# A change to a kernel

A Trainium2 kernel in Tile. Each change is traced through the code before it is run; then its result is given, and at the end why.

## The inputs

From the reference program:

~~~python
D_MODEL = 1024
BATCH = 1
SEQ = 512
DEPTH = 2
HEAD_DIM = 64
ROPE_THETA = 10000.0
RMS_EPS = 1e-6
NEG_INF = -1e30
FORCE_SCORE = 1e9
BAND_BLK = 128
DIL_GROUPS = ((128, 1), (512, 4), (2048, 16))
A_GROUPS = len(DIL_GROUPS)
A_HEADS = 4
A_WIDTH = A_GROUPS * A_HEADS * HEAD_DIM
A_OUT = A_HEADS * HEAD_DIM
NSA_HEADS = 8
NSA_KV = 2
NSA_REP = NSA_HEADS // NSA_KV
NSA_Q_WIDTH = NSA_HEADS * HEAD_DIM
NSA_KV_WIDTH = NSA_KV * HEAD_DIM
NSA_BRANCHES = 3
CMP_LEN = 32
CMP_STRIDE = 16
CMP_HID = 256
SEL_LEN = 64
SEL_TOPK = 16
SEL_QBLK = 64
WIN_LEN = 512
D_FF = 2816
CONV_W = 3
N_MOD = 6
IN_SIZES = (A_WIDTH, A_WIDTH, A_WIDTH, NSA_Q_WIDTH,
            NSA_KV_WIDTH, NSA_KV_WIDTH, NSA_KV_WIDTH, NSA_KV_WIDTH, NSA_KV_WIDTH, NSA_KV_WIDTH,
            NSA_HEADS * NSA_BRANCHES, D_MODEL, D_MODEL)
N_IN = sum(IN_SIZES)
kernel_name = 'hybrid_dilated_nsa_convffn_adaln_block'
_drawn_inputs = setup_inputs
def setup_inputs(seed: int = 0) -> dict:
    key = jax.random.key(seed)
    ks = jax.random.split(key, 24)
    f32 = jnp.float32
    D = D_MODEL
    def nrm(k, shape, std):
        return jax.random.normal(k, shape, f32) * std
    return {
        'x': nrm(ks[0], (BATCH, SEQ, D), 1.0),
        'c': nrm(ks[1], (BATCH, D), 1.0),
        'norm1_g': 1.0 + nrm(ks[2], (DEPTH, D), 0.02),
        'norm2_g': 1.0 + nrm(ks[3], (DEPTH, D), 0.02),
        'final_g': 1.0 + nrm(ks[4], (D,), 0.02),
        'w_mod': nrm(ks[5], (DEPTH, D, N_MOD * D), 0.5 * D ** -0.5),
        'b_mod': nrm(ks[6], (DEPTH, N_MOD * D), 0.01),
        'w_in': nrm(ks[7], (DEPTH, D, N_IN), D ** -0.5),
        'cmp_pe_k': nrm(ks[8], (DEPTH, CMP_LEN, HEAD_DIM), 0.1),
        'cmp_pe_v': nrm(ks[9], (DEPTH, CMP_LEN, HEAD_DIM), 0.1),
        'cmp_w1_k': nrm(ks[10], (DEPTH, CMP_LEN * HEAD_DIM, CMP_HID), (CMP_LEN * HEAD_DIM) ** -0.5),
        'cmp_w2_k': nrm(ks[11], (DEPTH, CMP_HID, HEAD_DIM), CMP_HID ** -0.5),
        'cmp_w1_v': nrm(ks[12], (DEPTH, CMP_LEN * HEAD_DIM, CMP_HID), (CMP_LEN * HEAD_DIM) ** -0.5),
        'cmp_w2_v': nrm(ks[13], (DEPTH, CMP_HID, HEAD_DIM), CMP_HID ** -0.5),
        'w_br_a': nrm(ks[14], (DEPTH, A_OUT, D), A_OUT ** -0.5),
        'w_br_b': nrm(ks[15], (DEPTH, NSA_Q_WIDTH, D), NSA_Q_WIDTH ** -0.5),
        'w_out': nrm(ks[16], (DEPTH, D, D), D ** -0.5),
        'w_up': nrm(ks[17], (DEPTH, D, 2 * D_FF), D ** -0.5),
        'conv_w': nrm(ks[18], (DEPTH, CONV_W, 2 * D_FF), 0.5),
        'conv_b': nrm(ks[19], (DEPTH, 2 * D_FF), 0.01),
        'w_down': nrm(ks[20], (DEPTH, D_FF, D), D_FF ** -0.5),
    }
def setup_inputs(seed=0):
    import zlib
    import numpy as np
    out = dict(_drawn_inputs(seed))
    spreads = {}
    factors = {'norm1_g': 8.0,
     'norm2_g': 8.0,
     'final_g': 2.875,
     'b_mod': 6.003,
     'cmp_pe_k': 8.0,
     'cmp_pe_v': 7.875,
     'cmp_w1_k': 4.229,
     'cmp_w2_k': 4.299,
     'conv_b': 8.0}
    for name, (base, spread) in spreads.items():
        noise = np.random.default_rng([zlib.crc32(name.encode()), seed]).standard_normal(out[name].shape)
        drawn = base * np.exp(spread * noise) if base else spread * noise
        out[name] = jnp.asarray(drawn.astype(out[name].dtype))
    for name, factor in factors.items():
        out[name] = (out[name] * factor).astype(out[name].dtype)
    return out
~~~

## The kernel

This version passes the check below. Parts that the changes do not touch are left out, as marked.

~~~python
from contextlib import ExitStack, contextmanager
from itertools import chain, zip_longest
import numpy as np
import concourse.bass as bass
import concourse.tile as tile
from concourse import mybir
from concourse._compat import with_exitstack
F32 = mybir.dt.float32
F32R = mybir.dt.float32r
AF = mybir.ActivationFunctionType
ALU = mybir.AluOpType
AX = mybir.AxisListType
P = 128
S = 512
D = 1024
NB = S // P
KD = D // P
DEPTH = 2
HD = 64
DFF = 2816
NF = DFF // P
NU = 2 * NF
NCMP = 31
NEG = -1e30
EPS = 1e-6
LATER = 0
FIRST_PE = 2
STEP_W = 1
GATE_AT = 10
GATE_STEP = 10
WARM = 256
C_TRI = 0
C_G0 = C_TRI + 512
C_G2 = C_G0 + 256
C_CM = C_G2 + P
C_VAL = C_CM + 4 * 32
C_COSN = C_VAL + 4
C_SINN = C_COSN + 256
C_COSP = C_SINN + 256
C_SINP = C_COSP + 256
C_END = C_SINP + 256
def shape_constants():
    t = np.zeros((P, C_END), np.float32)
    q = np.arange(P)[:, None]
    k = np.arange(P)[None, :]
    tri = np.where(k <= q, 0.0, NEG)
    t[:, C_TRI + 384:C_TRI + 512] = tri
    t[:, C_G0:C_G0 + P] = np.where(k >= q, 0.0, NEG)
    t[:, C_G0 + P:C_G0 + 2 * P] = tri
# ... lines 50 to 60 left out
    sin2 = np.concatenate([-sin, sin], 1)
    for src, nat, per in ((cos2, C_COSN, C_COSP), (sin2, C_SINN, C_SINP)):
        t[:, nat:nat + 256] = src.reshape(NB, P, HD).transpose(1, 0, 2).reshape(P, 256)
        t[:, per:per + 256] = src.reshape(P, NB, HD).reshape(P, 256)
    idn = np.concatenate([np.eye(P), np.ones((P, P))], 1).astype(np.float32)
    return {"consts": t, "idn": idn}
def part(gen, n, context):
    for i in range(n):
        with context():
            next(gen, None)
        if i % 2:
            yield
def together(*gens):
    gens = list(gens)
    while gens:
        for g in list(gens):
            if next(g, gens) is gens:
                gens.remove(g)
class Trunk:
    KEEP = dict(st=3, wh=2, wl=2, h=16, tmp=3)
    SLOTS = {
        "Y": dict(o=8, dq=12, cst=1),
        "AT": dict(a=14, v=4, p=8, pt=4, dk=6, mac=1, mss=3, z32=1, sig=1, sall=2, sw=2, sz=1, stN=1, stP=1,
                   s16=4, hid=1, hidT=1, zv=1, w2=1, vc=1, den=8, nm=8),
        "ME": dict(yy=20, m=16, gate=2, xn=6),
        "FF": dict(act=44, gate=2, wr=16),
        "ST": dict(macc=8, ms=20, prod=8, ws=16),
    }
    WIDE = ("wr", "ms", "macc", "ws")
    PBUFS = dict(mm=4, at=4)
    def __init__(self, ctx, tc, io, dbg=None):
        self.tc, self.nc, self.io, self.dbg = tc, tc.nc, io, dbg or {}
        self.keep = ctx.enter_context(tc.tile_pool(name="keep", bufs=1, side="right"))
        self.ps = ctx.enter_context(tc.tile_pool(name="ps", bufs=1, space=bass.MemoryType.PSUM))
        self.dr = ctx.enter_context(tc.tile_pool(name="dr", bufs=1, space=bass.MemoryType.DRAM))
        self.tags = {}
        self.n = 0
    @contextmanager
    def scope(self, name):
        with self.tc.tile_pool(name=name, bufs=1, side="left", reuse_waits="tile") as pool:
            old = dict(self.tags)
            for tag, n in self.SLOTS[name].items():
                self.tags[tag] = (pool, n // 2 if tag in self.WIDE else n)
            yield
            self.tags = old
    def t(self, tag, shape, dt=F32, bufs=None):
        self.n += 1
        pool, n = self.tags.get(tag, (self.keep, bufs or self.KEEP.get(tag)))
        return pool.tile(shape, dt, tag=tag, name=f"{tag}_{self.n}", bufs=n)
    def pt(self, tag, shape=None):
        self.n += 1
        return self.ps.tile(shape or [P, 512], F32, tag=tag, name=f"p{tag}_{self.n}", bufs=self.PBUFS[tag])
    def dump(self, name, ap):
        if name in self.dbg:
            self.nc.sync.dma_start(self.dbg[name], ap)
    def load_x(self, b, half):
        self.x[b, half] = self.t("h", [P, 512])
        self.nc.sync.dma_start(self.x[b, half], self.xd[b * P:(b + 1) * P, half * 512:half * 512 + 512])
    def setup(self):
        nc, io = self.nc, self.io
        c = self.t("idn", [P, 2 * P], bufs=1)
        crow = self.t("crow", [KD, P], bufs=1)
        nc.sync.dma_start(crow, io["c"].rearrange("l (k p) -> (l k) p", p=P))
        nc.sync.dma_start(c, io["idn"])
        self.ident = c[:, 0:P]
        self.ones = c[:, P:2 * P]
        rows = self.t("st", [P, 3, P])
        nc.sync.dma_start(rows[0:96, 0, :], io["b_mod"].rearrange("l (k p) -> (l k) p", p=P))
        nc.sync.dma_start(rows[96:112, 0, :], io["norm1_g"].rearrange("l (k p) -> (l k) p", p=P))
        nc.sync.dma_start(rows[112:128, 0, :], io["norm2_g"].rearrange("l (k p) -> (l k) p", p=P))
        self.xd = io["x"][0]
        self.x = {}
        for b in range(NB):
            for half in range(2):
                self.load_x(b, half)
        p0 = self.pt("at")
        nc.tensor.transpose(p0[:, 0:KD], crow, self.ident[0:KD, 0:KD])
        cc = self.t("cc", [P, KD], bufs=1)
# ... lines 139 to 145 left out
        nc.vector.memset(self.nhalf, -0.5)
        p1 = self.pt("at")
        nc.tensor.transpose(p1[:, 0:P], rows[:, 0, :], self.ident)
        vc = self.t("veccol", [P, P], bufs=1)
        nc.vector.tensor_copy(vc, p1[:, 0:P])
        self.bmc = lambda l, g, k, n: vc[:, l * 48 + g * KD + k:l * 48 + g * KD + k + n]
        self.ngc = lambda l, which, k, n: vc[:, 96 + 16 * which + 8 * l + k:96 + 16 * which + 8 * l + k + n]
    def setup_late(self):
        nc, io = self.nc, self.io
# ... lines 155 to 168 left out
        cols = self.t("cols", [P, 128 + 352], bufs=1)
        p1 = self.pt("at")
        nc.tensor.transpose(p1[:, 0:64], rows[0:64, 0, :], self.ident[0:64, 0:64])
        nc.tensor.transpose(p1[:, 64:128], rows[0:64, 1, :], self.ident[0:64, 0:64])
        p2 = self.pt("at")
        nc.tensor.transpose(p2[:, 0:128], rows[:, 2, :], self.ident)
        nc.tensor.transpose(p2[:, 128:256], rows[:, 3, :], self.ident)
        nc.tensor.transpose(p2[:, 256:352], rows[0:96, 4, :], self.ident[0:96, 0:96])
        nc.vector.tensor_copy(cols[:, 0:128], p1[:, 0:128])
        nc.vector.tensor_copy(cols[:, 128:480], p2[:, 0:352])
        self.pec = lambda s, l: cols[:, off["cmp_pe_" + s] + 16 * l:off["cmp_pe_" + s] + 16 * l + 16]
        self.pesw = lambda s, l: cols[:, 64 + off["cmp_pe_" + s] + 16 * l:64 + off["cmp_pe_" + s] + 16 * l + 16]
        self.cwc = lambda l, w, k: cols[:, 128 + (l * 3 + w) * NU + k:128 + (l * 3 + w) * NU + k + 1]
        self.cbc = lambda l, k: cols[:, 128 + 264 + l * NU + k:128 + 264 + l * NU + k + 1]
    def load_consts(self):
        self.cst = self.t("cst", [P, C_END])
        self.nc.sync.dma_start(self.cst, self.io["consts"])
    @contextmanager
    def later(self, on=True):
        if on:
            with self.tc.high_priority(offset=-LATER):
                yield
        else:
            yield
    def mod_sum(self, l, g, c0, n, tags, out, vector=True):
        nc, io = self.nc, self.io
        acc = self.t(tags[0], [P, n])
        out.append(acc)
        nk = min(KD, 1024 // n) if tags[1] in self.WIDE else 1
        for k0 in range(0, KD, nk):
            w = self.t(tags[1], [P, nk, n])
# ... lines 200 to 211 left out
    def mod_cols(self, acc, p):
        for j in range(p.shape[-1]):
            self.nc.tensor.matmul(p[:, j:j + 1], acc[:, j * P:(j + 1) * P], self.ones[:, 0:1], start=True, stop=True)
    def mod_part(self, l, g, c0, n, tags):
        acc = []
        yield from self.mod_sum(l, g, c0, n, tags, acc)
        p = self.pt("at")[:, 0:n // P]
        self.mod_cols(acc[0], p)
        return p, self.bmc(l, g, c0 // P, n // P)
    def first_mod(self, AB):
        nc, io = self.nc, self.io
        def sums(c0, n, out):
            tags = ("macc", "ms")
            for _ in zip(self.mod_sum(0, 1, c0, n, tags, out), self.mod_sum(0, 0, c0, n, tags, out, False)):
                yield
# ... lines 227 to 248 left out
        for i, (c0, n) in enumerate(chunks):
# ... lines 250 to 259 left out
            A, B = AB[0][:, k:k + m], AB[1][:, k:k + m]
# ... lines 261 to 268 left out
    def warm(self):
        p = self.pt("at")
        for b in range(NB):
            for half in range(2):
                self.nc.tensor.matmul(p[:, 0:WARM], self.ident, self.x[b, half][:, 0:WARM], start=True, stop=True)
    def mod_scale(self, l, which, A, c0, n, tags):
        nc = self.nc
        A = A[:, c0 // P:(c0 + n) // P]
        p, b = yield from self.mod_part(l, 3 * which + 1, c0, n, tags)
        nc.vector.tensor_tensor(A, p, b, op=ALU.add)
        nc.vector.scalar_tensor_tensor(A, A, 1.0, self.ngc(l, which, c0 // P, n // P), op0=ALU.add, op1=ALU.mult)
    def mod_shift(self, l, which, B, c0, n, tags):
        p, b = yield from self.mod_part(l, 3 * which, c0, n, tags)
        self.nc.vector.tensor_tensor(B[:, c0 // P:(c0 + n) // P], p, b, op=ALU.add)
    def mod_affine(self, l, which, AB, c0, n, tags):
        yield from self.mod_scale(l, which, AB[0], c0, n, tags)
        yield from self.mod_shift(l, which, AB[1], c0, n, tags)
    def new_AB(self):
        return self.t("modA", [P, KD], bufs=3), self.t("modB", [P, KD], bufs=3)
    def gate_row(self):
        self.n += 1
        return self.dr.tile([D], F32, tag="gd", name=f"gd{self.n}", bufs=2)
    def mod_gate(self, l, which, row, n, tags):
        nc = self.nc
        gc = self.t("gcol", [P, KD], bufs=2)
        for c0 in range(0, D, n):
            p, b = yield from self.mod_part(l, 3 * which + 2, c0, n, tags)
            nc.vector.tensor_tensor(gc[:, c0 // P:(c0 + n) // P], p, b, op=ALU.add)
        nc.sync.dma_start(row.rearrange("(k p) -> p k", p=P), gc)
    def row_bc(self, row, tag="gate"):
        out = []
        for half in range(2):
            g = self.t(tag, [P, 512])
            self.nc.sync.dma_start(g, row[half * 512:half * 512 + 512].partition_broadcast(P))
            out.append(g)
        return out
    def rstd(self, b, scratch):
        nc = self.nc
        ss = self.t("ss", [P, 2], bufs=4)
        for half in range(2):
            nc.scalar.activation(scratch[half], self.x[b, half], AF.Square, accum_out=ss[:, half:half + 1])
        nc.vector.tensor_tensor(ss[:, 0:1], ss[:, 0:1], ss[:, 1:2], op=ALU.add)
        nc.vector.tensor_scalar(ss[:, 0:1], ss[:, 0:1], 1.0 / D, EPS, op0=ALU.mult, op1=ALU.add)
        r = self.t("rs", [P, 1], bufs=4)
        nc.gpsimd.tensor_tensor(r, ss[:, 0:1], self.nhalf, op=ALU.pow)
        return r
    def norm_rows(self, blocks, tag):
        out = []
        for b in blocks:
            xn = [self.t(tag, [P, 512]) for _ in range(2)]
            r = self.rstd(b, xn)
            for half in range(2):
                self.nc.vector.tensor_scalar(xn[half], self.x[b, half], r, None, op0=ALU.mult)
            out.append(xn)
        return out
    def norm_chunk(self, xn, k, b0, AB, HL):
# ... lines 325 to 331 left out
        A, B = AB[0][:, k:k + 1], AB[1][:, k:k + 1]
# ... lines 333 to 336 left out
    def new_H(self):
        H = ([], [])
        for k in range(KD):
            for x in H:
                x.append(self.t("h", [P, S], F32R))
        return H
    def norm(self, AB, tag):
        xn = self.norm_rows((0, 1), tag)
        H = self.new_H()
        for k in range(6):
            self.norm_chunk(xn, k, 0, AB, H)
        xm = self.norm_rows((2, 3), tag)
        for k in (6, 7):
            self.norm_chunk(xn, k, 0, AB, H)
        for k in range(KD):
            self.norm_chunk(xm, k, 2, AB, H)
        return H
    def split(self, st, shape, tags=("wh", "wl")):
        hi = self.t(tags[0], shape, F32R)
        lo = self.t(tags[1], shape, F32R)
        self.nc.scalar.activation(hi, st, AF.Copy)
        self.nc.vector.tensor_sub(lo, st, hi.bitcast(F32))
        return hi, lo
    def w_tok(self, src, k0, nk, segs, N, tags=("wh", "wl")):
        st = self.t("st", [P, nk, N])
        off = 0
        for c0, c1 in segs:
            self.nc.sync.dma_start(st[:, :, off:off + c1 - c0],
                                   src[k0 * P:(k0 + nk) * P, c0:c1].rearrange("(k p) c -> p k c", p=P))
            off += c1 - c0
        return self.split(st, [P, nk, N], tags)
    def mm3(self, out, sh, sl, mh, ml, first, last):
        nc = self.nc
        nc.tensor.matmul(out, sh, mh, start=first, stop=False)
        nc.tensor.matmul(out, sh, ml, start=False, stop=False)
        nc.tensor.matmul(out, sl, mh, start=False, stop=last)
    def proj_steps(self, src, segs, H, evac, perm=False, tags="mm", resident=0, rtag=None, order=((0, 1), (2, 3)),
                   wtags=("wh", "wl"), ahead=False):
        N = sum(b - a for a, b in segs)
# ... lines 376 to 379 left out
        ps = [self.pt(tags) for _ in range(NB)]
        nk = len(H[0])
        def mm(b, k, w, e):
            s = slice(b, S, 4) if perm else slice(b * P, (b + 1) * P)
            self.mm3(ps[b][:, :N], H[0][k][:, s], H[1][k][:, s], w[0][:, e, :], w[1][:, e, :], k == 0, k == nk - 1)
# ... lines 385 to 405 left out
    def proj_tok(self, *args, **kw):
        for _ in self.proj_steps(*args, **kw):
            pass
    def proj_feat(self, src, c0, H, out):
        wh, wl = self.w_tok(src, 0, KD, [(c0, c0 + P)], P)
        for k in range(KD):
            self.mm3f(out, wh[:, k], wl[:, k], H[0][k], H[1][k], k == 0, k == KD - 1)
    def proj_feat_halves(self, src, cols, H, tags, nk=KD):
        ws = []
        for c0 in cols:
            parts = [self.w_tok(src, k0, nk, [(c0, c0 + P)], P, tags) for k0 in range(0, KD, nk)]
            ws.append([[w[e][:, k] for w in parts for k in range(nk)] for e in range(2)])
        ps = [self.pt("mm") for _ in cols]
        for half in range(2):
            s = slice(half * 256, half * 256 + 256)
            for (wh, wl), p in zip(ws, ps):
                for k in range(KD):
                    self.mm3f(p[:, s], wh[k], wl[k], H[0][k][:, s], H[1][k][:, s], k == 0, k == KD - 1)
        return ps
    def mm3f(self, out, wh, wl, hh, hl, first, last):
        nc = self.nc
        nc.tensor.matmul(out, wh, hh, start=first, stop=False)
        nc.tensor.matmul(out, wh, hl, start=False, stop=False)
        nc.tensor.matmul(out, wl, hh, start=False, stop=last)
    def rope_terms(self, a, m, src, cosc, sinc, b, nh):
        nc = self.nc
        co = self.cst[:, cosc + b * HD:cosc + (b + 1) * HD]
        si = self.cst[:, sinc + b * HD:sinc + (b + 1) * HD]
        s4 = src.rearrange("p (h u f) -> p h u f", u=2, f=32)
        si4 = si.rearrange("p (u f) -> p u f", u=2)[:, None, :, :].to_broadcast([P, nh, 2, 32])
        nc.vector.tensor_tensor(m.rearrange("p (h u f) -> p h u f", u=2, f=32), s4[:, :, ::-1, :], si4, op=ALU.mult)
        co3 = co[:, None, :].to_broadcast([P, nh, HD])
        nc.vector.tensor_tensor(a.rearrange("p (h f) -> p h f", f=HD), src.rearrange("p (h f) -> p h f", f=HD), co3, op=ALU.mult)
    def qs_pair(self, blocks, tag):
        nc = self.nc
        p = self.pt("at")
        for b in range(NB):
            nc.tensor.transpose(p[:, b * P:(b + 1) * P], blocks[b], self.ident)
        out = []
        for h in range(2):
            o = self.t(tag, [P, S], F32R)
            a, z = slice(h * 64, h * 64 + 64), slice(64 - h * 64, 128 - h * 64)
            nc.scalar.activation(o[a, :], p[a, :], AF.Copy)
            nc.vector.tensor_sub(o[z, :], p[a, :], o[a, :].bitcast(F32))
            out.append(o)
        return out
    def k_dup(self, blocks, tag):
        nc = self.nc
        p = self.pt("at")
        for b in range(NB):
            nc.tensor.transpose(p[:, b * P:(b + 1) * P], blocks[b].rearrange("p u d -> p (u d)"), self.ident)
        kh = self.t(tag, [P, S], F32R)
        kl = self.t(tag, [P, S], F32R)
        nc.scalar.activation(kh, p, AF.Copy)
        nc.vector.tensor_sub(kl, p, kh.bitcast(F32))
        return kh, kl
    def softmax_rows(self, ps, mask, pout, negm, den):
        nc = self.nc
        nc.vector.tensor_tensor_reduce(out=pout, in0=ps, in1=mask, scale=-0.125, scalar=3e38, op0=ALU.add, op1=ALU.min,
                                       accum_out=negm)
        nc.scalar.activation(pout, pout, AF.Exp, bias=negm, scale=-1.0, accum_out=den)
    def hilo(self, src, hi, lo, scale=1.0):
        nc = self.nc
        nc.scalar.activation(hi, src, AF.Copy, scale=scale)
        if scale == 1.0:
            nc.vector.tensor_sub(lo, src, hi.bitcast(F32))
        else:
            nc.vector.scalar_tensor_tensor(lo, src, scale, hi.bitcast(F32), op0=ALU.mult, op1=ALU.subtract)
    def dil_proj(self, l, H, g, **kw):
        nc, W = self.nc, self.io["w_in"][l]
        qk = [self.t("dq", [P, 512]) for b in range(NB)]
        kd = [self.t("dq", [P, 4, 2, HD]) for b in range(NB)]
        def ev(b, p):
            nc.scalar.activation(qk[b], p, AF.Copy)
            tmp = self.t("tmp", [P, 512])
            self.rope_terms(qk[b], tmp, qk[b], C_COSP if g else C_COSN, C_SINP if g else C_SINN, b, 8)
            x, m = (z[:, 256:].rearrange("p (h f) -> p h f", f=HD)[:, :, None, :].to_broadcast([P, 4, 2, HD]) for z in (qk[b], tmp))
            nc.gpsimd.tensor_tensor(kd[b], x, m, op=ALU.add)
            nc.vector.tensor_add(qk[b][:, 0:256], qk[b][:, 0:256], tmp[:, 0:256])
        return qk, kd, self.proj_steps(W, [(256 * g, 256 * g + 256), (768 + 256 * g, 1024 + 256 * g)], H, ev, perm=g > 0, **kw)
    def dil_heads(self, g, qk, kd, V, out):
        nc, cst = self.nc, self.cst
        st = self.stN if g == 0 else self.stP[:, :, g - 1, :]
        qs, pps, pos = {}, {}, {}
        def probs(h):
            if h % 2 == 0:
                qs[h], qs[h + 1] = self.qs_pair([qk[b][:, h * HD:(h + 2) * HD] for b in range(NB)], "dk")
            kh, kl = self.k_dup([kd[b][:, h] for b in range(NB)], "dk")
            q = qs.pop(h)
            pps[h] = []
            if g == 0:
                for bb in range(2):
                    p = self.pt("at", [P, 2, 256])
                    pp = self.t("p", [P, 2, 256])
                    for e in range(2):
                        b = 2 * bb + e
                        c0 = P if b == 0 else 0
                        ks = slice((b - 1) * P + c0, (b + 1) * P)
                        nc.tensor.matmul(p[:, e, c0:], q[:, b * P:(b + 1) * P], kh[:, ks], start=True, stop=False)
                        nc.tensor.matmul(p[:, e, c0:], q[:, b * P:(b + 1) * P], kl[:, ks], start=False, stop=True)
                    for e in range(2):
                        b = 2 * bb + e
                        c0 = P if b == 0 else 0
                        self.softmax_rows(p[:, e, c0:], cst[:, C_G0 + c0:C_G0 + 256], pp[:, e, c0:],
                                          st[:, b, h:h + 1], st[:, b, 4 + h:5 + h])
                    pps[h].append(pp)
            else:
                p = self.pt("at", [P, NB, P])
                pp = self.t("p", [P, NB, P])
                for b in range(NB):
                    s = slice(b * P, (b + 1) * P)
                    nc.tensor.matmul(p[:, b], q[:, s], kh[:, s], start=True, stop=False)
                    nc.tensor.matmul(p[:, b], q[:, s], kl[:, s], start=False, stop=True)
                mask = cst[:, C_TRI + 384:C_TRI + 512] if g == 1 else cst[:, C_G2:C_G2 + P]
                for b in range(NB):
                    self.softmax_rows(p[:, b], mask, pp[:, b], st[:, b, h:h + 1], st[:, b, 4 + h:5 + h])
                pps[h].append(pp)
# ... lines 523 to 568 left out
    def values0(self, l, H):
        nc = self.nc
        V0 = [v[:, e] for v in (self.t("v", [P, 2, 256]) for _ in range(2)) for e in range(2)]
        sig = self.t("sig", [P, NB, 24], bufs=1)
        def ev(b, p):
            nc.scalar.activation(sig[:, b, :], p[:, 256:280], AF.Tanh, scale=0.5)
            nc.scalar.activation(V0[b], p[:, 0:256], AF.Copy)
        yield V0
        yield from self.proj_steps(self.io["w_in"][l], [(1536, 1792), (3584, 3608)], H, ev, ahead=True)
        nc.vector.tensor_scalar(sig, sig, 1.0, 0.5, op0=ALU.add, op1=ALU.mult)
        self.sg = sig.rearrange("p b (h r) -> p b h r", r=3)
    def values12(self, l, H):
        V12 = [self.t("v", [P, 512]) for b in range(NB)]
        yield [v[:, 0:256] for v in V12], [v[:, 256:512] for v in V12]
        yield from self.proj_steps(self.io["w_in"][l], [(1792, 2304)], H,
                                   lambda b, p: self.nc.scalar.activation(V12[b], p, AF.Copy), perm=True)
    def dil_combine(self, l, O):
        nc = self.nc
        sd = self.dr.tile([S, 24], F32, tag="sd", name=f"sd{l}", bufs=1)
        nc.sync.dma_start(sd[:, 0:8].rearrange("(i p) c -> p i c", p=P), self.stN)
        nc.sync.dma_start(sd[:, 8:24].rearrange("(p b) c -> p b c", b=NB), self.stP.rearrange("p b g c -> p b (g c)"))
        Wt = []
        for view in (sd.rearrange("(i p) c -> p i c", p=P), sd.rearrange("(p b) c -> p b c", b=NB)):
            st = self.t("sall", [P, NB, 24], bufs=2)
            nc.sync.dma_start(st, view)
            sv = st.rearrange("p b (g s h) -> p b g s h", g=3, s=2)
            mn = self.t("s16", [P, NB, 4], bufs=4)
            nc.vector.tensor_tensor(mn, sv[:, :, 0, 0, :], sv[:, :, 1, 0, :], op=ALU.min)
            nc.vector.tensor_tensor(mn, mn, sv[:, :, 2, 0, :], op=ALU.min)
            e = self.t("sw", [P, NB, 3, 4], bufs=2)
            nc.vector.tensor_tensor(e, mn[:, :, None, :].to_broadcast([P, NB, 3, 4]), sv[:, :, :, 0, :], op=ALU.subtract)
            nc.scalar.activation(e, e, AF.Exp)
            z = self.t("sz", [P, NB, 3, 4], bufs=1)
            nc.vector.tensor_tensor(z, e, sv[:, :, :, 1, :], op=ALU.mult)
            zs = self.t("s16", [P, NB, 4], bufs=4)
            nc.vector.tensor_tensor(zs, z[:, :, 0, :], z[:, :, 1, :], op=ALU.add)
            nc.vector.tensor_tensor(zs, zs, z[:, :, 2, :], op=ALU.add)
            nc.vector.reciprocal(zs, zs)
            nc.vector.tensor_tensor(e, e, zs[:, :, None, :].to_broadcast([P, NB, 3, 4]), op=ALU.mult)
            Wt.append(e)
        y = [self.t("o", [P, S]) for c in range(2)]
        for hp in range(2):
            for g in range(3):
                w = Wt[min(g, 1)][:, :, g, 2 * hp:2 * hp + 2, None].to_broadcast([P, NB, 2, HD])
                nc.vector.tensor_tensor(O[g][hp], O[g][hp], w, op=ALU.mult)
            nc.vector.tensor_add(O[1][hp], O[1][hp], O[2][hp])
            pn, pp = self.pt("at"), self.pt("at", [P, NB, P])
            for b in range(NB):
                nc.tensor.transpose(pn[:, b * P:(b + 1) * P], O[0][hp][:, b].rearrange("p u d -> p (u d)"), self.ident)
                nc.tensor.transpose(pp[:, b], O[1][hp][:, b].rearrange("p u d -> p (u d)"), self.ident)
            yn = self.t("tmp", [P, 512])
            nc.scalar.activation(yn, pn, AF.Copy)
            nc.vector.tensor_tensor(y[hp].rearrange("p (i b) -> p b i", b=NB), pp, yn.rearrange("p (i b) -> p b i", b=NB), op=ALU.add)
        return y
    def cmp_proj(self, l, H, tags):
        return self.proj_feat_halves(self.io["w_in"][l], (2816, 2944), H, tags)
    def cmp_steps(self, l, H, ps, wtags):
        w = [self.w_tok(self.io["w_in"][l], 0, 2, [(2816, 3072)], 256, wtags)]
        yield
        for k0 in range(0, KD, 2):
            wh, wl = w.pop()
            if k0 + 2 < KD:
                w.append(self.w_tok(self.io["w_in"][l], k0 + 2, 2, [(2816, 3072)], 256, wtags))
            for k in (k0, k0 + 1):
                for m, p in enumerate(ps):
                    c = slice(m * P, (m + 1) * P)
                    self.mm3f(p, wh[:, k - k0, c], wl[:, k - k0, c], H[0][k], H[1][k], k == 0, k == KD - 1)
            yield
    def cmp_blocks(self, l, ps):
        nc = self.nc
        T2 = {}
# ... lines 640 to 651 left out
    def compress(self, l, T2, KC):
        nc, io = self.nc, self.io
        for which in "kv":
# ... lines 655 to 676 left out
            if which == "k":
                for c in range(2):
                    nc.tensor.matmul(po[:, 0:62], w2[:, c].rearrange("p u d -> p (u d)"), hT[:, c], start=c == 0, stop=c == 1)
                KC["k"] = self.t("z32", [P, 2, 31], bufs=1)
                nc.vector.tensor_copy(KC["k"], po[:, 0:62].rearrange("p (g n) -> p g n", g=2))
            else:
                for g in range(2):
                    for c in range(2):
# ... lines 685 to 691 left out
            yield
    def nsa_keys(self, l, H, V, kd):
        nc = self.nc
        for b in range(NB):
            V.append(self.t("a", [P, 2, 2, P], F32R))
        for g in range(2):
            for bb in range(2):
                kd[g, bb] = self.t("dq", [P, 2, 2, 2, HD])
        def ev(b, p):
            kk = self.t("tmp", [P, 256])
            v = p.rearrange("p (r s c) -> p r s c", r=2, s=2)
            nc.scalar.activation(kk.rearrange("p (r c) -> p r c", r=2), v[:, :, 0, :], AF.Copy)
            vv = v[:, :, 1, :].rearrange("p r (g d) -> p r g d", g=2)
            nc.scalar.activation(V[b][:, :, :, 0:HD], vv, AF.Copy)
            nc.vector.tensor_sub(V[b][:, :, :, HD:P], vv, V[b][:, :, :, 0:HD].bitcast(F32))
            tmp = self.t("tmp", [P, 512])[:, 0:256]
            self.rope_terms(kk, tmp, kk, C_COSN, C_SINN, b, 4)
            for g in range(2):
                x, m = (z.rearrange("p (r g d) -> p r g d", r=2, g=2)[:, :, g, None, :].to_broadcast([P, 2, 2, HD]) for z in (kk, tmp))
                nc.gpsimd.tensor_tensor(kd[g, b // 2][:, b % 2], x, m, op=ALU.add)
        yield from self.proj_steps(self.io["w_in"][l], [(3072, 3584)], H, ev)
    def nsa_queries(self, l, H, KC, qr, PC):
        nc, cst, sg = self.nc, self.cst, self.sg
        qn = [self.t("dq", [P, 512]) for b in range(NB)]
        for g in range(2):
            for bb in range(2):
                qr[g, bb] = self.t("dq", [P, 2, 256])
        def ev(b, p):
            nc.scalar.activation(qn[b], p, AF.Copy)
            t, m = self.t("tmp", [P, 512]), self.t("tmp", [P, 512])
            self.rope_terms(t, m, qn[b], C_COSN, C_SINN, b, 8)
            for g in range(2):
                c = slice(g * 256, g * 256 + 256)
                nc.vector.tensor_tensor(qr[g, b // 2][:, b % 2], t[:, c], m[:, c], op=ALU.add)
        KZ = []
        for g in range(2):
            z = self.t("p", [P, 4, 4, 32])
            nc.gpsimd.memset(z, 0.0)
            for h in range(4):
                nc.gpsimd.tensor_copy(z[:, h, h, 0:31], KC["k"][:, g])
            kz = [self.t("p", [P, 4, P], F32R) for _ in range(2)]
            self.hilo(z.rearrange("p a h n -> p a (h n)"), *kz)
            KZ.append(kz)
        yield from self.proj_steps(self.io["w_in"][l], [(2304, 2816)], H, ev)
        for g in range(2):
            ps = self.pt("at")
            for hp in range(2):
                qs = self.qs_pair([qn[b][:, (2 * g + hp) * P:(2 * g + hp + 1) * P] for b in range(NB)], "dk")
                for u in range(2):
                    h = 2 * hp + u
                    for e in range(2):
                        nc.tensor.matmul(ps, KZ[g][e][:, h], qs[u], start=h + e == 0, stop=h + e == 4)
            st = self.t("tmp", [P, S])
            nc.scalar.activation(st, ps, AF.Copy)
            p = self.pt("at", [P, NB, 4, 32])
            for b in range(NB):
                nc.tensor.transpose(p[:, b].rearrange("p h n -> p (h n)"), st[:, b * P:(b + 1) * P], self.ident)
            pc = self.t("a", [P, NB, 4, 32])
            cm = cst[:, C_CM:C_CM + 128].rearrange("p (b n) -> p b n", b=4)[:, :, None, :].to_broadcast([P, NB, 4, 32])
            nc.vector.tensor_tensor(pc, p, cm, op=ALU.add)
            mx = self.t("s16", [P, NB, 4])
            nc.vector.tensor_reduce(mx, pc, op=ALU.max, axis=AX.X)
            nc.vector.tensor_tensor(pc, pc, mx[:, :, :, None].to_broadcast([P, NB, 4, 32]), op=ALU.subtract)
            nc.scalar.activation(pc, pc, AF.Exp, scale=0.125)
            den = self.t("s16", [P, NB, 4])
            nc.vector.tensor_reduce(den, pc, op=ALU.add, axis=AX.X)
            nc.vector.reciprocal(den, den)
            nc.vector.tensor_tensor(den, den, sg[:, :, 4 * g:4 * g + 4, 0], op=ALU.mult)
            nc.vector.tensor_tensor(den, den, cst[:, C_VAL:C_VAL + 4, None].to_broadcast([P, NB, 4]), op=ALU.mult)
            nc.vector.tensor_tensor(pc, pc, den[:, :, :, None].to_broadcast([P, NB, 4, 32]), op=ALU.mult)
            PC.append(pc)
            yield
    def nsa(self, KC, V, kd, qr, PC, y):
        nc, cst, sg = self.nc, self.cst, self.sg
        KT, QS, OP = {}, {}, {}
        def prep(g):
            for r in range(2):
                KT[g, r] = self.k_dup([kd[g, b // 2][:, b % 2, r] for b in range(NB)], "a")
            QS[g] = []
            for hp in range(2):
                QS[g] += self.qs_pair([qr[g, b // 2][:, b % 2, hp * P:(hp + 1) * P] for b in range(NB)], "a")
            for c in range(2):
                y.append(self.t("o", [P, S]))
        def probs(g, i, r, out):
            n = P * (i + 1)
            tri = cst[:, C_TRI + 512 - n:C_TRI + 512]
            den = self.t("den", [P, 4])
            kh, kl = KT[g, r]
            for h in range(4):
                p = self.pt("at")
                q = QS[g][h][:, i * P:(i + 1) * P]
                nc.tensor.matmul(p[:, :n], q, kh[:, :n], start=True, stop=False)
                nc.tensor.matmul(p[:, :n], q, kl[:, :n], start=False, stop=True)
                pp = self.t("p", [P, 512])
                nm = self.t("nm", [P, 1])
                self.softmax_rows(p[:, :n], tri, pp[:, :n], nm, den[:, h:h + 1])
                out.append(pp)
                yield
            w = self.t("den", [P, 4])
            nc.vector.reciprocal(w, den)
            nc.vector.tensor_tensor(w, w, sg[:, i, 4 * g:4 * g + 4, 1 + r], op=ALU.mult)
            for h in range(4):
                nc.vector.tensor_scalar(out[h][:, :n], out[h][:, :n], w[:, h:h + 1], None, op0=ALU.mult)
        def pv(o, src, v, rows, first, last):
            p = self.pt("at")
            for h in range(4):
                nc.tensor.transpose(p[rows, h * P:(h + 1) * P], src(h), self.ident)
            th, tl = self.t("pt", [P, 512], F32R), self.t("pt", [P, 512], F32R)
            self.hilo(p[rows], th[rows], tl[rows])
            nc.tensor.matmul(o, v, th[rows], start=first, stop=False)
            nc.tensor.matmul(o, v, tl[rows], start=False, stop=last)
        def values(g, i, r, Ps):
            if r == 0:
                OP[g, i] = self.pt("at")
            o = OP[g, i]
            for j in range(i + 1):
                pv(o, lambda h: Ps[h][:, j * P:(j + 1) * P], V[j][:, r, g, :], slice(0, P), r + j == 0, False)
                yield
            if r == 0:
                return
            pv(o, lambda h: PC[g][:, i, h, :], KC["v"][:, g, :], slice(0, 32), False, True)
            ol = self.t("tmp", [P, 512])
            nc.scalar.activation(ol[0:64, :], o[64:128, :], AF.Copy)
            o4 = o.rearrange("p (c u q) -> p c u q", c=2, u=2)
            l4 = ol.rearrange("p (c u q) -> p c u q", c=2, u=2)
            for c in range(2):
                for u in range(2):
                    nc.vector.tensor_tensor(y[2 * g + c][u * 64:u * 64 + 64, i * P:(i + 1) * P], o4[0:64, c, u, :],
                                            l4[0:64, c, u, :], op=ALU.add)
            yield
        before = iter(())
        for g in range(2):
            prep(g)
            for i in range(NB):
                for r in range(2):
                    Ps = []
                    for _ in zip_longest(probs(g, i, r, Ps), before):
                        yield STEP_W + i
                    before = values(g, i, r, Ps)
        for _ in before:
            yield STEP_W + i
    def gates(self, l, H, G):
        W = self.io["w_in"][l]
        for m in range(KD):
            for c0 in (3608, 4632):
                pg = self.pt("mm")
                self.proj_feat(W, c0 + m * P, H, pg)
                sg = self.t("dq", [P, S])
                self.nc.scalar.activation(sg, pg, AF.Tanh, scale=0.5)
                G.append(sg)
                yield
    def merge(self, l, G, yA, yB):
        nc, io = self.nc, self.io
        M = ([], [])
        Y = []
        for ys in (yA, yB):
            hl = ([], [])
            for y in ys:
                hi, lo = self.t("yy", [P, S], F32R), self.t("yy", [P, S], F32R)
                self.hilo(y, hi, lo)
                hl[0].append(hi)
                hl[1].append(lo)
            Y.append(hl)
        for m2 in range(4):
            wa = self.w_tok(io["w_br_a"][l], 0, 2, [(m2 * 256, m2 * 256 + 256)], 256)
            wb = self.w_tok(io["w_br_b"][l], 0, 4, [(m2 * 256, m2 * 256 + 256)], 256)
            for m in (2 * m2, 2 * m2 + 1):
                cs = slice((m % 2) * P, (m % 2 + 1) * P)
                parts = []
                for x, w in ((0, wa), (1, wb)):
                    py = self.pt("at")
                    nk = len(Y[x][0])
                    for k in range(nk):
                        self.mm3f(py, w[0][:, k, cs], w[1][:, k, cs], Y[x][0][k], Y[x][1][k], k == 0, k == nk - 1)
                    sg = G[2 * m + x]
                    nc.vector.scalar_tensor_tensor(sg, sg, 1.0, py, op0=ALU.add, op1=ALU.mult)
                    parts.append(sg)
                nc.vector.tensor_add(parts[0], parts[0], parts[1])
                hi, lo = self.t("m", [P, S], F32R), self.t("m", [P, S], F32R)
                self.hilo(parts[0], hi, lo, 0.5)
                M[0].append(hi)
                M[1].append(lo)
        return M
    def residual(self, src, Hs, row, rtag, spill=True):
        nc = self.nc
        new = self.dr.tile([S, D], F32, tag="xd", name=f"xd_{self.n}", bufs=2) if spill else None
        for b in range(NB):
            for half in range(2):
                self.load_x(b, half)
        gate = []
        for half in range(2):
            cs = slice(half * 512, half * 512 + 512)
            def ev(b, p):
                if not gate:
                    gate.extend(self.row_bc(row))
                t = self.t("tmp", [P, 512])
                nc.vector.tensor_tensor(t, p, gate[half], op=ALU.mult)
                x = self.x[b, half]
                nc.vector.tensor_add(x, x, t)
                if spill:
                    nc.sync.dma_start(new[b * P:(b + 1) * P, cs], x)
            yield from self.proj_steps(src, [(half * 512, half * 512 + 512)], Hs, ev, tags=("mm", "at")[half],
                                       resident=8 * half, rtag=rtag,
                                       order=((0, 1), (2, 3)) if spill else ((0,), (1,), (2,), (3,)))
        self.xd = new
    def ffn_early(self, l, H):
        cols = (0, NF, 1, NF + 1)
        return dict(zip(cols, self.proj_feat_halves(self.io["w_up"][l], [c * P for c in cols], H, ("yy", "yy"), 4)))
    def ffn(self, l, H, act, early):
        nc, io = self.nc, self.io
        W = io["w_up"][l]
        for j in range(NF):
            u2 = self.t("wr", [P, 2, S])
            for e, col in enumerate((j, NF + j)):
                p = early.get(col)
                if p is None:
                    p = self.pt("mm")
                    self.proj_feat(W, col * P, H, p)
                u = u2[:, e]
# ... lines 911 to 923 left out
    def run(self):
        nc, io = self.nc, self.io
        self.setup()
        AB = self.new_AB()
        for l in range(DEPTH):
            with self.scope("Y"):
                if l == 0:
                    with self.scope("ST"):
                        xn = self.norm_rows(range(NB), "dq")
                        H = self.new_H()
                        sw = ("ws", "ws")
                        d0 = self.dil_proj(l, H, 0, wtags=sw, ahead=True)
                        pc = [self.pt("at") for _ in range(2)]
                        c0 = self.cmp_steps(l, H, pc, sw)
                        T2 = None
                        mod = self.first_mod(AB)
# ... lines 940 to 943 left out
                        for k in mod:
                            self.norm_chunk(xn, k, 0, AB, H)
                            if k % 2:
                                next(d0[2])
                                next(c0)
                            if k == 6:
                                self.load_consts()
                                self.setup_late()
                else:
                    T2 = self.cmp_blocks(l, pc)
                    d0 = self.dil_proj(l, H, 0)
# ... lines 955 to 957 left out
                with self.scope("AT"):
                    self.stN, self.stP = self.t("stN", [P, NB, 8]), self.t("stP", [P, NB, 2, 8])
                    low = ("mac", "mss")
                    v0 = self.values0(l, H)
                    V0 = next(v0)
                    next(v0)
                    together(d0[2])
                    together(v0)
                    T2 = T2 or self.cmp_blocks(l, pc)
                    gate1, ABn = self.gate_row(), self.new_AB()
                    mods = chain(self.mod_gate(l, 0, gate1, 512, low), *(self.mod_affine(l, 1, ABn, c0, 512, low) for c0 in (0, 512)))
                    d1 = self.dil_proj(l, H, 1)
                    O0, O1, O2, KC, VN, kd, qr, PC, G, yB = [], [], [], {}, [], {}, {}, [], [], []
                    together(self.dil_heads(0, *d0[:2], V0, O0), d1[2], part(mods, 16, self.later))
                    v12 = self.values12(l, H)
                    V1, V2 = next(v12)
                    together(v12, self.compress(l, T2, KC), part(mods, 16, self.later))
                    AB = ABn
                    d2 = self.dil_proj(l, H, 2)
                    together(self.dil_heads(1, *d1[:2], V1, O1), d2[2], part(mods, 16, self.later))
                    together(mods)
                    together(self.dil_heads(2, *d2[:2], V2, O2), self.nsa_keys(l, H, VN, kd))
                    together(self.nsa_queries(l, H, KC, qr, PC))
                    yA = self.dil_combine(l, (O0, O1, O2))
                    gates, due = self.gates(l, H, G), 0
                    for size in self.nsa(KC, VN, kd, qr, PC, yB):
                        due += size
                        while due >= GATE_AT:
                            due -= GATE_STEP
                            next(gates, None)
                    together(gates)
                with self.scope("ME"):
                    M = self.merge(l, G, yA, yB)
                    together(self.residual(io["w_out"][l], M, gate1, "yy"))
                    H = self.norm(AB, "xn")
                    early = self.ffn_early(l, H)
            if l == 0 and "x1" in self.dbg:
                for b in range(NB):
                    for hf in range(2):
                        nc.sync.dma_start(self.dbg["x1"][b * P:(b + 1) * P, hf * 512:hf * 512 + 512], self.x[b, hf])
            with self.scope("FF"):
                act = ([], [])
                gate2 = self.gate_row()
                mods = [self.mod_gate(l, 1, gate2, 1024, ("wr", "wr"))]
                if l + 1 < DEPTH:
                    AB = self.new_AB()
                    mods.append(self.mod_affine(l + 1, 0, AB, 0, 1024, ("wr", "wr")))
                together(self.ffn(l, H, act, early), chain(*mods))
                together(self.residual(io["w_down"][l], act, gate2, "wr", l + 1 < DEPTH))
                if l + 1 < DEPTH:
                    H = self.norm(AB, "act")
                    pc = self.cmp_proj(l + 1, H, ("wr", "wr"))
                else:
                    fg = self.row_bc(io["final_g"], "act")
                    for b in range(NB):
# ... lines 1013 to 1017 left out
@with_exitstack
def trunk_kernel(ctx: ExitStack, tc: tile.TileContext, io, dbg=None):
    Trunk(ctx, tc, io, dbg).run()
_INS = ["x", "c", "norm1_g", "norm2_g", "final_g", "w_mod", "b_mod", "w_in", "cmp_pe_k", "cmp_pe_v",
        "cmp_w1_k", "cmp_w2_k", "cmp_w1_v", "cmp_w2_v", "w_br_a", "w_br_b", "w_out", "w_up",
        "conv_w", "conv_b", "w_down"]
def kernel(**inputs):
# ... lines 1025 to 1028 left out
    for name in _INS:
        a = np.ascontiguousarray(inputs[name])
        arrays[f"in_{name}_dram"] = a
        io[name] = nc.dram_tensor(f"in_{name}_dram", a.shape, mybir.dt.from_np(a.dtype), kind="ExternalInput").ap()
    for name, a in shape_constants().items():
        arrays[f"{name}_dram"] = a
        io[name] = nc.dram_tensor(f"{name}_dram", a.shape, F32, kind="ExternalInput").ap()
    io["out"] = nc.dram_tensor("out_0_dram", (1, S, D), F32, kind="ExternalOutput").ap()
    with tile.TileContext(nc) as tc:
        trunk_kernel(tc, io)
    r = _run(nc, [arrays], core_ids=[0])
    return r.results[0]["out_0_dram"]
~~~

## The check

Each version is built for the chip and then run in the instruction-level simulator with its race detector on. The run must end, and the outputs must be finite and agree with the reference within bounds. A version can fail by a data race, a semaphore race, a deadlock, NaN or inf, wrong values, a read of memory that it has not written, or a refusal by the build. The simulator fills memory that was never written with NaN and refuses most reads of bytes that still belong to an earlier tile. Tile gives a tile its slot at its first write; tiles of one tag take their slots in the order in which the code first writes them, while other ready work may be reordered; a deadlock over slots is found when the kernel is built. The race detector takes semaphore waits and drains, with what follows from them, as order. Queue order serves between TensorE's matmuls and transposes, except in the row-tile case below; on another engine it does not order a compute instruction's write after an earlier compute instruction's read, whatever the distance. It also counts as data races, when nothing orders them, two engines on one PSUM bank and 32-partition quadrant, reads included; two matmuls from different row tiles of one tiling mode into one bank and quadrant; and two Pool instructions in which different Q7 cores both read or both write the same 16 partitions, the cores being counted from each operand's start partition. A wait on an engine's compute instruction covers its earlier compute instructions. Most reads of SBUF or PSUM bytes last written under another tensor's name are refused, padding included.

## Change 1, to the kernel above

~~~diff
--- before.py
+++ after.py
@@ -25,6 +25,8 @@
 EPS = 1e-6
 LATER = 0
 FIRST_PE = 2
+PREP1 = 2
+NSA_MM = 2
 STEP_W = 1
 GATE_AT = 10
 GATE_STEP = 10
@@ -79,22 +81,23 @@
 class Trunk:
     KEEP = dict(st=3, wh=2, wl=2, h=16, tmp=3)
     SLOTS = {
-        "Y": dict(o=8, dq=12, cst=1),
-        "AT": dict(a=14, v=4, p=8, pt=4, dk=6, mac=1, mss=3, z32=1, sig=1, sall=2, sw=2, sz=1, stN=1, stP=1,
+        "Y": dict(o=8, dq=14, cst=1),
+        "AT": dict(a=14, v=4, p=8, pt=4, dk=6, mac=1, mss=2, z32=1, sig=1, sall=2, sw=2, sz=1, stN=1, stP=1,
                    s16=4, hid=1, hidT=1, zv=1, w2=1, vc=1, den=8, nm=8),
-        "ME": dict(yy=20, m=16, gate=2, xn=6),
+        "ME": dict(yy=18, m=16, gate=2, xn=6),
         "FF": dict(act=44, gate=2, wr=16),
         "ST": dict(macc=8, ms=20, prod=8, ws=16),
     }
     WIDE = ("wr", "ms", "macc", "ws")
-    PBUFS = dict(mm=4, at=4)
     def __init__(self, ctx, tc, io, dbg=None):
         self.tc, self.nc, self.io, self.dbg = tc, tc.nc, io, dbg or {}
-        self.keep = ctx.enter_context(tc.tile_pool(name="keep", bufs=1, side="right"))
-        self.ps = ctx.enter_context(tc.tile_pool(name="ps", bufs=1, space=bass.MemoryType.PSUM))
-        self.dr = ctx.enter_context(tc.tile_pool(name="dr", bufs=1, space=bass.MemoryType.DRAM))
         self.tags = {}
         self.n = 0
+        self.keep = ctx.enter_context(tc.tile_pool(name="keep", bufs=1, side="right"))
+        self.ps = None
+        self.psum(4)
+        ctx.callback(lambda: self.ps.close())
+        self.dr = ctx.enter_context(tc.tile_pool(name="dr", bufs=1, space=bass.MemoryType.DRAM))
     @contextmanager
     def scope(self, name):
         with self.tc.tile_pool(name=name, bufs=1, side="left", reuse_waits="tile") as pool:
@@ -107,9 +110,16 @@
         self.n += 1
         pool, n = self.tags.get(tag, (self.keep, bufs or self.KEEP.get(tag)))
         return pool.tile(shape, dt, tag=tag, name=f"{tag}_{self.n}", bufs=n)
+    def psum(self, n):
+        if self.ps:
+            self.ps.close()
+        self.n += 1
+        self.ps = ExitStack()
+        self.psp = self.ps.enter_context(self.tc.tile_pool(name=f"ps{self.n}", bufs=1, space=bass.MemoryType.PSUM, reuse_waits="tile"))
+        self.PBUFS = dict(mm=n, at=8 - n)
     def pt(self, tag, shape=None):
         self.n += 1
-        return self.ps.tile(shape or [P, 512], F32, tag=tag, name=f"p{tag}_{self.n}", bufs=self.PBUFS[tag])
+        return self.psp.tile(shape or [P, 512], F32, tag=tag, name=f"p{tag}_{self.n}", bufs=self.PBUFS[tag])
     def dump(self, name, ap):
         if name in self.dbg:
             self.nc.sync.dma_start(self.dbg[name], ap)
@@ -764,12 +774,13 @@
     def nsa(self, KC, V, kd, qr, PC, y):
         nc, cst, sg = self.nc, self.cst, self.sg
         KT, QS, OP = {}, {}, {}
+        kt_tag, qs_tags = ("a", "dk"), (("a",) * 4, ("dk", "dk", "mss", "mss"))
         def prep(g):
             for r in range(2):
-                KT[g, r] = self.k_dup([kd[g, b // 2][:, b % 2, r] for b in range(NB)], "a")
+                KT[g, r] = self.k_dup([kd[g, b // 2][:, b % 2, r] for b in range(NB)], kt_tag[g])
             QS[g] = []
             for hp in range(2):
-                QS[g] += self.qs_pair([qr[g, b // 2][:, b % 2, hp * P:(hp + 1) * P] for b in range(NB)], "a")
+                QS[g] += self.qs_pair([qr[g, b // 2][:, b % 2, hp * P:(hp + 1) * P] for b in range(NB)], qs_tags[g][2 * hp])
             for c in range(2):
                 y.append(self.t("o", [P, S]))
         def probs(g, i, r, out):
@@ -820,9 +831,11 @@
                                             l4[0:64, c, u, :], op=ALU.add)
             yield
         before = iter(())
+        prep(0)
         for g in range(2):
-            prep(g)
             for i in range(NB):
+                if g == 0 and i == PREP1:
+                    prep(1)
                 for r in range(2):
                     Ps = []
                     for _ in zip_longest(probs(g, i, r, Ps), before):
@@ -836,7 +849,7 @@
             for c0 in (3608, 4632):
                 pg = self.pt("mm")
                 self.proj_feat(W, c0 + m * P, H, pg)
-                sg = self.t("dq", [P, S])
+                sg = self.t("dq" if len(G) < 14 else "o", [P, S])
                 self.nc.scalar.activation(sg, pg, AF.Tanh, scale=0.5)
                 G.append(sg)
                 yield
@@ -979,6 +992,7 @@
                     together(self.dil_heads(2, *d2[:2], V2, O2), self.nsa_keys(l, H, VN, kd))
                     together(self.nsa_queries(l, H, KC, qr, PC))
                     yA = self.dil_combine(l, (O0, O1, O2))
+                    self.psum(NSA_MM)
                     gates, due = self.gates(l, H, G), 0
                     for size in self.nsa(KC, VN, kd, qr, PC, yB):
                         due += size
@@ -986,6 +1000,7 @@
                             due -= GATE_STEP
                             next(gates, None)
                     together(gates)
+                    self.psum(4)
                 with self.scope("ME"):
                     M = self.merge(l, G, yA, yB)
                     together(self.residual(io["w_out"][l], M, gate1, "yy"))
~~~

### Trace

**Step 1. The diff, in order.**
- Constants: `PREP1 = 2` and `NSA_MM = 2` are added.
- `SLOTS`: `dq` 12 to 14, `mss` 3 to 2, `yy` 20 to 18. The class attribute `PBUFS` goes.
- `__init__`: `tags` and `n` are set earlier. The PSUM pool comes from `psum(4)`, with a closing callback on `ctx`.
- `psum(n)`: closes the open PSUM pool and opens one with `mm=n`, `at=8-n`, `reuse_waits="tile"`. `pt` draws from `self.psp`.
- `nsa`: g=1 keys use `dk`, its queries `dk` and `mss`. `prep(0)` runs before the loop, `prep(1)` at g=0, i=2.
- `gates`: G[14] and G[15] use tag `o`.
- `run`: `psum(2)` before `gates`/`nsa`, `psum(4)` after `together(gates)`.

**Step 2. Construction of the PSUM pool.** `self.n = 0` precedes `self.psum(4)`, which increments it. `self.ps = None` skips the first close. `PBUFS` becomes an instance attribute before any `pt`. Banks: 4+4, then 2+6, then 4+4, each of 2 KiB, which is the 8 banks the Trainium skill gives per partition. The callback closes whichever pool is last. Closed.

**Step 3. Is a PSUM tile live in program order across a swap?** At `psum(2)`, `pc` has been consumed by `cmp_blocks`, called before the dilated heads. The projections and `dil_combine` have issued their evacuations. `gates(...)` and `nsa(...)` are generators, so their `pt` calls happen after the swap. At `psum(4)`, the `nsa` loop has exhausted its trailing `before`, and `together(gates)` has emitted all tanh evacuations. `early` and the layer-1 `pc` are created under a 4/4 pool, and `pc` is consumed before the next `psum(2)`. No handle is used after its pool closes.

**Step 4. Are bank accesses ordered across the swap?** A bank that was `mm` may become `at`, with a ScalarE or VectorE reader still in flight. The new pool has `reuse_waits="tile"`, the option the SBUF scopes already rely on to reuse one another's bytes. A new tile then waits for the releases of the old tiles in its bytes, and releases depend on all accessors. Each tile fills or is padded to a bank, so two live tiles never share one.

**Step 5. Can the second swap deadlock?** In the old kernel 16 G tiles met 12 `dq` slots. G[0..11] filled them, and G[12..15] waited in the four `mm` banks until `merge` read G[0] onward. With two `mm` banks that would leave too few banks. Now 14 G go to `dq` and two to `o`. In `o`, `yA` holds 2, `yB` holds 4, G takes 2: 8 of 8. The tag of the O tiles is left out, but `dil_combine` has read them all. Hence every tanh can run without `merge`, and both `mm` banks drain before the new pool needs them.

**Step 6. When do the gates find `dq` slots?** At the start of `nsa`, `kd` holds 4 and `qr` 4; `qn` is dead. Free: 14-8 = 6. `prep(0)` frees 4 more. The count `due` adds 4+4 at i=0 and 8+8 at i=1, so 24 when `prep(1)` runs, meaning two gates. `prep(1)` frees the last four. At the end of g=0 the sum is 80, eight gates. For g=1 it is 9 at i=0 (a five-yield `before` on the first trip), then 16, 24, 32, and a 20 tail: 181, so all 16 are emitted. G[14] comes at 150, during the last i=3, r=1 trip, after `y[2]` and `y[3]` were first written. First-write order in `o` is consistent. Closed.

**Step 7. `nsa` tags.** `a`: V 4, PC 2, KT[0] 4, QS[0] 4 = 14 of 14. `dk`: two `k_dup` calls give 4, the hp=0 pair 2 = 6 of 6. Earlier `dk` tiles were query and key copies whose last matmuls precede. `mss`: `qs_tags[1][2]` is `"mss"`, and `qs_pair` allocates two there, 2 of 2. `together(mods)` ends the weight stream before. Its tile is `[P, 1, 512]` F32, 2048 bytes, equal to `[P, S]` F32R. The index `2 * hp` gives 0 and 2 only. Both halves of each query tile are written, by `o[a, :]` and `o[z, :]`, before the matmuls.

**Step 8. Does `prep(1)` read finished data and keep `y` in order?** `nsa_keys` and `nsa_queries` ran to their end, so `kd[1, *]` and `qr[1, *]` are written. `y` gets indices 0, 1 from `prep(0)` and 2, 3 from `prep(1)`. `values` for g=0 touches `y[0]`, `y[1]`, for g=1 `y[2]`, `y[3]`. `prep(1)` comes before `KT[1, r]` is used. While it runs, `OP[0, 1]` is live in `at`; five other `at` banks serve its four short tiles. No wait cycle.

**Step 9. Reduced `mss` in `mod_sum`.** `nk = 1` outside `WIDE`, and each trip makes one `w`. The consuming lines are left out; the visible loop needs one live tile, so two slots only lower the overlap.

**Step 10. `yy` at 18.** `merge` makes 6 y times hi/lo = 12. `ffn_early` makes 4 columns times 2 parts times hi/lo = 16, all live together, within 18. The residual's resident tiles are in the partly left-out `proj_steps`; eight hi/lo pairs would be 16. The `merge` tiles are released without waiting on the residual.

**Step 11. Space.** `dq` grows by 4096 bytes. In ME, `yy` shrinks by 4096, if its tiles are 2 KiB: net zero. In AT, `mss` returns 2048: net +2048. Printed AT slots of 2 KiB are now a 14, v 4, p 8, pt 4, dk 6, mac 1, mss 2 = 39, or 79872 bytes, plus small tiles; ME has yy 18, m 16, gate 2, xn 6 = 42, or 86016 bytes. Thus AT may add about 6 KiB of small tiles before exceeding the earlier ME peak. ST gains 4096 with no offset. Its chunk sizes, `prod` shapes and the `hid`/`w2` shapes are left out, so the full totals cannot be formed. This remains an open risk, not a finding.

**Step 12. Engines.** The moved operations keep engine and operand kind: transposes into PSUM, ScalarE and VectorE evacuation, and nothing on Pool touches PSUM. Every accumulation restarts with `start=True` in its own bank, so stale written-bits after a swap do not enter.

**Step 13. Weighing.** No fault follows from the printed lines. The riskiest new access is the first write into a swapped PSUM bank, closed by `reuse_waits="tile"` together with 16 G slots that drain without `merge`. Remaining doubt is the SBUF total in ST and AT, which would be a build refusal. A pass is expected.

Verdict before the run: it passes the check (chance of passing: 80 in 100).

### Result

The version passed the check.

## Why change 1 passed

A near version deadlocked:

~~~text
DeadlockException: Deadlock detected!
Tile h_1178_4839 (needed by I-4840, InstDMACopy from kernel.py::127) is waiting for a slot of tag 'h' of pool 'keep' (bufs=16); all of that tag's slots are held by h_38_154, h_39_155, h_40_156, h_41_157, h_42_158, h_43_159, h_44_160, h_45_161, h_46_162, h_47_163, h_48_164, h_49_165, h_50_166, h_51_167, h_52_168, h_53_169.
Tile dq_1030_4232 (needed by I-4233, InstActivation from kernel.py::849) is waiting for a slot of tag 'dq' of pool 'Y' (bufs=12); all of that tag's slots are held by dq_1002_4130, dq_674_2946, dq_707_3062, dq_732_3153, dq_762_3262, dq_784_3346, dq_801_3415, dq_828_3517, dq_845_3586, dq_920_3832, dq_953_3948, dq_978_4039.
[cut]
~~~

From that version to this one:

~~~diff
--- before.py
+++ after.py
@@ -26,4 +26,5 @@
 LATER = 0
 FIRST_PE = 2
+PREP1 = 2
 NSA_MM = 2
 STEP_W = 1
@@ -81,8 +82,8 @@
     KEEP = dict(st=3, wh=2, wl=2, h=16, tmp=3)
     SLOTS = {
-        "Y": dict(o=8, dq=12, cst=1),
-        "AT": dict(a=14, v=4, p=8, pt=4, dk=6, mac=1, mss=3, z32=1, sig=1, sall=2, sw=2, sz=1, stN=1, stP=1,
+        "Y": dict(o=8, dq=14, cst=1),
+        "AT": dict(a=14, v=4, p=8, pt=4, dk=6, mac=1, mss=2, z32=1, sig=1, sall=2, sw=2, sz=1, stN=1, stP=1,
                    s16=4, hid=1, hidT=1, zv=1, w2=1, vc=1, den=8, nm=8),
-        "ME": dict(yy=20, m=16, gate=2, xn=6),
+        "ME": dict(yy=18, m=16, gate=2, xn=6),
         "FF": dict(act=44, gate=2, wr=16),
         "ST": dict(macc=8, ms=20, prod=8, ws=16),
@@ -774,10 +775,11 @@
         nc, cst, sg = self.nc, self.cst, self.sg
         KT, QS, OP = {}, {}, {}
+        kt_tag, qs_tags = ("a", "dk"), (("a",) * 4, ("dk", "dk", "mss", "mss"))
         def prep(g):
             for r in range(2):
-                KT[g, r] = self.k_dup([kd[g, b // 2][:, b % 2, r] for b in range(NB)], "a")
+                KT[g, r] = self.k_dup([kd[g, b // 2][:, b % 2, r] for b in range(NB)], kt_tag[g])
             QS[g] = []
             for hp in range(2):
-                QS[g] += self.qs_pair([qr[g, b // 2][:, b % 2, hp * P:(hp + 1) * P] for b in range(NB)], "a")
+                QS[g] += self.qs_pair([qr[g, b // 2][:, b % 2, hp * P:(hp + 1) * P] for b in range(NB)], qs_tags[g][2 * hp])
             for c in range(2):
                 y.append(self.t("o", [P, S]))
@@ -830,7 +832,9 @@
             yield
         before = iter(())
+        prep(0)
         for g in range(2):
-            prep(g)
             for i in range(NB):
+                if g == 0 and i == PREP1:
+                    prep(1)
                 for r in range(2):
                     Ps = []
@@ -846,5 +850,5 @@
                 pg = self.pt("mm")
                 self.proj_feat(W, c0 + m * P, H, pg)
-                sg = self.t("dq", [P, S])
+                sg = self.t("dq" if len(G) < 14 else "o", [P, S])
                 self.nc.scalar.activation(sg, pg, AF.Tanh, scale=0.5)
                 G.append(sg)
~~~

The easiest place to break was the swap to two `mm` banks while sixteen `G` tiles must live until `merge`. The old kernel had 12 `dq` slots, so `G[12]` to `G[15]` waited unevacuated in four `mm` banks while `merge` freed `dq` slots.

The near version has `NSA_MM = 2`, twelve `dq` slots and all gates in `dq`. Its message fits: the Activation writing `dq_1030` waits, and twelve tiles hold the slots. They read as `G[0]` to `G[11]`: eight ids up to `dq_845`, then a wider gap to `dq_920` where `prep(1)` falls. `h_1178` waits because the `h` slots are still held, likely for the unissued matmuls of later gates.

Only two of the four remaining gates fit in `mm`. By the code, `G[14]` and `G[15]` then cannot issue their matmuls and keep their weights in the two `wh` and two `wl` slots, which `merge` needs for `wa` and `wb`; so `merge` cannot read `G[0]` and no `dq` slot is freed. The printed part of the message does not show that wait.

Here `dq=14` and `"dq" if len(G) < 14 else "o"` give 14 + 2 slots. `o` holds 2 `yA`, 4 `yB` and 2 `G`, eight of eight. Every tanh can therefore run before `merge`.

The deciding rule, from the code and the message, is that tiles needed until a later phase must all get slots if the swapped banks cannot hold the rest and the work left unissued keeps slots that the later phase needs.

On a chip. No chip run of this version is shown, and a pass in the simulator leaves that open.

The trace in hindsight. Step 5 decided it: it predicted that two `mm` banks would leave too few, the near version's failure, and counted `o` at eight of eight. Step 6 recounts correctly: 24 at `prep(1)`, 80 after g=0, 181 in all, sixteen gates.

Step 12 is false in "Every accumulation restarts with `start=True` in its own bank": `dil_heads` puts four groups `p[:, b]` in one tile, and `proj_feat_halves` puts two. Each finishes before the next starts there, so its conclusion stands.

Steps 9, 10 and 11 rested partly on left-out lines, and step 4 on what `reuse_waits="tile"` does. The pass settles the build's space and, for the checker, the ordering at the bank swap.

To carry over. When a change takes PSUM banks from a phase whose results stay live until a later phase, count whether the result slots alone hold all of them; results parked in the removed banks can close a slot deadlock.
